# A change to a kernel

A Trainium2 kernel in Tile. Each change is traced through the code before it is run; then its result is given, and at the end why.

## The inputs

From the reference program:

~~~python
D_MODEL = 1024
BATCH = 1
SEQ = 512
DEPTH = 1
GRID_W = 64
CTX_LEN = 256
CONV_CH = 512
CONV_GROUPS = 8
GLA_HEADS = 4
GLA_DK = 64
GLA_DV = 128
GLA_KEY = GLA_HEADS * GLA_DK
GLA_VAL = GLA_HEADS * GLA_DV
GLA_GATE_RANK = 16
GLA_TAU = 16.0
GLA_CHUNK = 16
MIX_WIDTH = CONV_CH + GLA_VAL
OFF_AB = 0
OFF_AC = OFF_AB + CONV_CH
OFF_AX = OFF_AC + CONV_CH
OFF_Q = OFF_AX + CONV_CH
OFF_K = OFF_Q + GLA_KEY
OFF_V = OFF_K + GLA_KEY
OFF_R = OFF_V + GLA_VAL
OFF_GF = OFF_R + GLA_VAL
OFF_GB = OFF_GF + GLA_GATE_RANK
D_PROJ = OFF_GB + GLA_GATE_RANK
N_GROUPS = 4
EXPERTS_PER_GROUP = 4
N_EXPERTS = N_GROUPS * EXPERTS_PER_GROUP
TOP_K_IN_GROUP = 2
D_EXPERT = 512
LN_EPS = 1e-5
RMS_EPS = 1e-6
DEEPNORM_ALPHA = (2.0 * DEPTH) ** 0.25
DEEPNORM_BETA = (8.0 * DEPTH) ** -0.25
kernel_name = "hymba_conv_gla_hmoe_diffusion_layer"
_drawn_inputs = setup_inputs
def setup_inputs(seed: int = 0) -> dict:
    key = jax.random.key(seed)
    ks = jax.random.split(key, 28)
    f32 = jnp.float32
    L, D = DEPTH, D_MODEL
    def nrm(k, shape, s):
        return jax.random.normal(k, shape, f32) * s
    return {
        "x": nrm(ks[0], (BATCH, SEQ, D), 1.0),
        "c": nrm(ks[1], (BATCH, D), 1.0),
        "ctx": nrm(ks[2], (BATCH, CTX_LEN, D), 1.0),
        "c_ctx": nrm(ks[3], (D,), 1.0),
        "ln_in_g": 1.0 + nrm(ks[4], (D,), 0.02),
        "ln_in_b": nrm(ks[5], (D,), 0.02),
        "w_ada": nrm(ks[6], (L, D, 6 * D), D ** -0.5),
        "b_ada": nrm(ks[7], (L, 6 * D), 0.02),
        "w_in": nrm(ks[8], (L, D, D_PROJ), D ** -0.5),
        "conv_w": nrm(ks[9], (L, 3, CONV_CH), 3 ** -0.5),
        "conv_b": nrm(ks[10], (L, CONV_CH), 0.02),
        "gate_w2_fwd": nrm(ks[11], (L, GLA_GATE_RANK, GLA_KEY), GLA_GATE_RANK ** -0.5),
        "gate_b_fwd": nrm(ks[12], (L, GLA_KEY), 0.02),
        "gate_w2_bwd": nrm(ks[13], (L, GLA_GATE_RANK, GLA_KEY), GLA_GATE_RANK ** -0.5),
        "gate_b_bwd": nrm(ks[14], (L, GLA_KEY), 0.02),
        "gla_norm_g": 1.0 + nrm(ks[15], (L, GLA_DV), 0.02),
        "w_out": nrm(ks[16], (L, MIX_WIDTH, D), MIX_WIDTH ** -0.5 * DEEPNORM_BETA),
        "ln1_g": 1.0 + nrm(ks[17], (L, D), 0.02),
        "ln1_b": nrm(ks[18], (L, D), 0.02),
        "router_group_w": nrm(ks[19], (L, D, N_GROUPS), D ** -0.5),
        "router_group_b": nrm(ks[20], (L, N_GROUPS), 0.01),
        "router_expert_w": nrm(ks[21], (L, D, N_EXPERTS), D ** -0.5),
        "router_expert_b": nrm(ks[22], (L, N_EXPERTS), 0.01),
        "expert_w1": nrm(ks[23], (L, N_EXPERTS, D, D_EXPERT), D ** -0.5),
        "expert_w3": nrm(ks[24], (L, N_EXPERTS, D, D_EXPERT), D ** -0.5),
        "expert_w2": nrm(ks[25], (L, N_EXPERTS, D_EXPERT, D), D_EXPERT ** -0.5 * DEEPNORM_BETA),
        "ln2_g": 1.0 + nrm(ks[26], (L, D), 0.02),
        "ln2_b": nrm(ks[27], (L, D), 0.02),
    }
def setup_inputs(seed=0):
    import zlib
    import numpy as np
    out = dict(_drawn_inputs(seed))
    spreads = {}
    factors = {'ctx': 2.789,
     'conv_b': 7.85,
     'gate_b_fwd': 8.0,
     'gate_b_bwd': 8.0,
     'gla_norm_g': 7.885,
     'router_group_b': 23.423,
     'router_expert_b': 22.979,
     'ln2_g': 8.096,
     'ln2_b': 8.78}
    for name, (base, spread) in spreads.items():
        noise = np.random.default_rng([zlib.crc32(name.encode()), seed]).standard_normal(out[name].shape)
        drawn = base * np.exp(spread * noise) if base else spread * noise
        out[name] = jnp.asarray(drawn.astype(out[name].dtype))
    for name, factor in factors.items():
        out[name] = (out[name] * factor).astype(out[name].dtype)
    return out
~~~

## The kernel

This version passes the check below. Parts that the changes do not touch are left out, as marked.

~~~python
import math
from contextlib import ExitStack, contextmanager, nullcontext
import concourse.bass as bass
import concourse.tile as tile
from concourse import mybir
from concourse._compat import with_exitstack
FT = mybir.dt.float32
FR = mybir.dt.float32r
BF = mybir.dt.bfloat16
I32 = mybir.dt.int32
U8 = mybir.dt.uint8
AF = mybir.ActivationFunctionType
OP = mybir.AluOpType
AX = mybir.AxisListType
PSUM = bass.MemoryType.PSUM
P = 128
D = 1024
KC = D // P
T = 512
NT = T // P
CT = 256
NCT = CT // P
GW = 64
NH = 4
DK = 64
DV = 128
C = 64
NCH = T // C
OFF_AB, OFF_AC, OFF_AX, OFF_Q, OFF_K, OFF_V, OFF_R, OFF_GF = 0, 512, 1024, 1536, 1792, 2048, 2560, 3072
DPROJ = 3104
TAU = 16.0
LN_EPS = 1e-5
RMS_EPS = 1e-6
ALPHA = 2.0 ** 0.25
NE, NG, EG = 16, 4, 4
# ... lines 36 to 42 stand in the diff
PR_TOK = 500
STEPS = ["s0 F h0 s1 F y0 h1 s2 F y1 h2 s3 F y2 h3 F y3 F".split()]
WARM0, WARM1, WARM2, WARM4 = 28, 8, 10, 38
def dview(ap, off, pat):
    return bass.AP(tensor=ap.tensor, offset=ap.offset + off, ap=pat)
@with_exitstack
def layer(ctx: ExitStack, tc: tile.TileContext, a, out, dbg=None):
    nc = tc.nc
    V, S, G, PE = nc.vector, nc.scalar, nc.gpsimd, nc.tensor
    const = ctx.enter_context(tc.tile_pool(name="const", bufs=1))
    drp = ctx.enter_context(tc.tile_pool(name="drp", bufs=1, space=bass.MemoryType.DRAM))
    psx = ExitStack()
    ps = psx.enter_context(tc.tile_pool(name="ps", bufs=1, space=PSUM))
    wsp = ctx.enter_context(tc.tile_pool(name="wsp", bufs=1))
    rt = ctx.enter_context(tc.tile_pool(name="rt", bufs=1))
    ph1 = ExitStack()
    sb = ph1.enter_context(tc.tile_pool(name="sb", bufs=1))
    def pmm(w=512, name="mm"):
        return ps.tile([P, w], FT, name=name, tag="mm", bufs=2)
# ... lines 62 to 67 left out
    def p8(shape, dt, name):
        return sb.tile(shape, dt, name=name, tag="p8", bufs=5)
    def h8(shape, dt, name):
        return wsp.tile(shape, dt, name=name, tag="h8", bufs=4)
    def q4(shape, dt, name):
        return sb.tile(shape, dt, name=name, tag="q4", bufs=1)
    def m8(shape, dt, name):
        return wsp.tile(shape, dt, name=name, tag="mw", bufs=2)
    def e8(shape, dt, name):
        return wsp.tile(shape, dt, name=name, tag="ew", bufs=2)
    def gated(ins, dep):
        tc.add_manual_dep(ins.ins, dep.ins.name, mybir.DependencyInfo(mybir.DependencyClass.Sync,
                                                                      mybir.DependencyReason.DATA))
    @contextmanager
    def in_order(*engines, dma=False):
# ... lines 83 to 85 left out
        for e in engines:
            prev = None
            for i in bb.instructions[n0:]:
                if i.engine != e.engine or ("DMA" in type(i).__name__) != dma:
                    continue
                if prev is not None:
# ... lines 92 to 96 left out
    def t2(shape, dt, name):
        return sb.tile(shape, dt, name=name, tag="t2", bufs=4)
    def u2(shape, dt, name):
        return sb.tile(shape, dt, name=name, tag="u2", bufs=2)
    def raw8(shape, name="raw"):
        return wsp.tile(shape, FT, name=name, tag="raw", bufs=4)
    def halves(shape, dt, name, pool=p8):
        n = shape[1] // 2
        parts = [pool([shape[0], n] + shape[2:], dt, f"{name}{i}") for i in range(2)]
        return [parts[k // n][:, k % n] for k in range(2 * n)]
    def mm(o, lhsT, rhs, prio=0, **kw):
        if not prio:
            return PE.matmul(o, lhsT, rhs, **kw)
        with tc.high_priority(prio):
            return PE.matmul(o, lhsT, rhs, **kw)
    def transpose4(pool_tile, srcs, prio=0):
        for j, s in enumerate(srcs):
            if prio:
                with tc.high_priority(prio):
                    PE.transpose(pool_tile[:, j * P:(j + 1) * P], s, ident)
            else:
                PE.transpose(pool_tile[:, j * P:(j + 1) * P], s, ident)
    def warm(n, bank=None):
        o = (bank or pbg)()
        for _ in range(n):
            PE.transpose(o[:, :P], ident, ident)
    class Bank:
        def __init__(self, prio=0):
            self.first, self.prio = None, prio
        def mm(self, o, lhsT, rhs):
            kw = dict(start=self.first is None, stop=False, skip_group_check=True)
            if self.first is None:
                self.first = mm(o, lhsT, rhs, self.prio, **kw)
                return
            with tc.issue_after(self.first.ins):
                mm(o, lhsT, rhs, self.prio, **kw)
    start = ExitStack()
    start.enter_context(in_order(PE, V, S))
    xz = halves([P, NT, D], FT, "xz", m8)
    for i in range(NT):
        nc.sync.dma_start(xz[i], a["x"][0, i * P:(i + 1) * P, :])
    vecs = [t2([P, P], FT, "vecs") for _ in range(2)]
    for v in vecs:
        V.memset(v, 0.0)
    jp = t2([P, P], I32, "jp")
    G.iota(jp, pattern=[[1, P]], base=0, channel_multiplier=-1)
    ident = const.tile([P, P], FT)
    V.tensor_scalar(ident, jp, 0.0, None, op0=OP.is_equal)
# ... lines 145 to 162 left out
    vload(V1B, 8, a["ln1_b"][0])
    sel = sb.tile([P, 32], FT, name="sel")
    V.tensor_reduce(sel, ident.rearrange("p (j q) -> p q j", q=32), axis=AX.X, op=OP.add)
# ... lines 166 to 172 left out
    def ada_load(c0, hf, tile8=None):
# ... lines 174 to 180 left out
    def ada_mm(pa, r, half, prio, q=0, last=True):
# ... lines 182 to 192 left out
        for q, (c0, hf) in enumerate(parts):
# ... lines 194 to 218 left out
        V.tensor_scalar(dst, src, eps, None, op0=OP.add)
        pows.append(G.tensor_tensor(dst, dst, nhalf[:, :dst.shape[1]], op=OP.pow))
    def ln_finish(pool, st, name, keep=False):
        mv = pool.tile([P, 4], FT, name=name + "mv", tag="mvk" if keep else "mv", bufs=4)
        V.bn_aggr(mv[:, 0:2], st)
        rstd_of(mv[:, 2:3], mv[:, 1:2], LN_EPS)
        if not keep:
            ln_bias(mv)
        return mv
    def ln_bias(mv):
        V.scalar_tensor_tensor(mv[:, 3:4], mv[:, 0:1], -1.0, mv[:, 2:3], op0=OP.mult, op1=OP.mult)
    def ln_bn(pool, src, name):
        st = pool.tile([P, 2, 6], FT, name=name + "st", tag="bn", bufs=4)
# ... lines 232 to 239 left out
        S.activation(dst, src, AF.Identity, bias=mv[:, 3:4], scale=mv[:, 2:3])
# ... lines 241 to 265 left out
    def x_transpose(i):
        for h in range(2):
            pt = ptp()
# ... lines 269 to 287 left out
                hi = wsp.tile([P, step, w], FR, name="whi", tag="whi", bufs=4)
                lo = wsp.tile([P, step, w], FR, name="wlo", tag="wlo", bufs=4)
# ... lines 290 to 306 left out
        mm(o, lh, rh, start=first, stop=False)
        mm(o, lh, rl, start=False, stop=False)
        mm(o, ll, rh, start=False, stop=last)
# ... lines 310 to 319 left out
    def dup(dst, src, h0, scale):
        for j in range(2):
            for half in range(2):
                S.activation(dst[half * DK:(half + 1) * DK, h0 + j, :], src[j * DK:(j + 1) * DK, :], AF.Copy,
                             scale=scale)
# ... lines 325 to 334 left out
    pa = [pgl(), pgl()]
# ... lines 336 to 357 left out
    V.tensor_scalar(tri, jp, 0.0, None, op0=OP.is_gt)
    onepi = sb.tile([P, P], FT, name="onepi")
    V.tensor_scalar(onepi, ident, 1.0, None, op0=OP.add)
# ... lines 361 to 368 left out
        V.scalar_tensor_tensor(w_, jp, 0.0, blk, op0=op_, op1=OP.mult)
# ... lines 370 to 386 left out
        for part in range(3):
# ... lines 388 to 393 left out
    pa = [pgl(), pbg()]
# ... lines 395 to 431 left out
    for i in range(NCT):
        with tc.issue_after(ends[V]):
            mv = ln_stats(sb, cz[:, i, :], "c")
        affine(cz[:, i, :], cz[:, i, :], mv)
    zcT_ = m8([P, KC, CT], FT, "zcT")
    for k2 in range(0, KC, 2):
        pt = ptp()
# ... lines 439 to 485 left out
        S.activation(m, pz, AF.Identity, bias=vcol[:, VGB + h:VGB + h + 1])
# ... lines 487 to 491 left out
        V.scalar_tensor_tensor(m, m, 0.0, e, op0=OP.min, op1=OP.subtract)
# ... lines 493 to 516 left out
        exps.append(S.activation(ep, d, AF.Exp, scale=1.0 / TAU))
        exps.append(S.activation(d, d, AF.Exp, scale=-1.0 / TAU))
        V.tensor_tensor(qst[:, h, :], qst[:, h, :], ep, op=OP.mult)
        V.tensor_tensor(kst[:, h, :], kst[:, h, :], d, op=OP.mult)
    for h in range(NH):
        g = logsig_cum(lowC, h, CT, ones_c)
        last = sb.tile([P, 1], FT, name="clast", tag="clast", bufs=2)
        V.tensor_scalar(last[0:DK], g[0:DK, CT - 1:CT], 1.0 / TAU, None, op0=OP.mult)
        V.tensor_scalar(last[DK:P], g[DK:P, 0:1], 1.0 / TAU, None, op0=OP.mult)
        exps.append(S.activation(g, g, AF.Exp, bias=last, scale=-1.0 / TAU))
# ... lines 527 to 536 left out
    for i in range(NCT):
        pt = ptp()
        transpose4(pt, [kcs[:, h, i * P:(i + 1) * P] for h in range(NH)])
        S.copy(kcT[:, i].rearrange("p h d -> p (h d)"), pt)
    st = halves([P, NCH, NH, DV], FT, "st", lambda *z: (m8 if z[2] == "st1" else p8)(*z))
# ... lines 542 to 552 left out
    for i in range(NT):
        pt = ptp()
# ... lines 555 to 585 left out
    def conv(half):
        us, ys = [], []
        if half == 0:
            yl = [sb.tile([P, T], FR, name="yl0", tag=f"low{T}", bufs=1), t2([P, T], FR, "yl0")]
        else:
            y8 = q4([P, 2, T], FR, "yl1")
            yl = [y8[:, 0], y8[:, 1]]
# ... lines 593 to 629 left out
    for _ in conv(0):
# ... lines 631 to 639 left out
    def brow(t, ap1d):
        return nc.sync.dma_start(t, dview(ap1d, 0, [[0, P], [1, D]]))
# ... lines 642 to 663 left out
    def heads(i):
        A, qh = Aq[i]
        po = pgl(512, "po")
# ... lines 667 to 675 left out
        V.tensor_tensor(sq, ov, ov, op=OP.mult)
        ss = sb.tile([P, NH], FT, name="ss", tag="ss", bufs=4)
        V.tensor_reduce(ss, sq, axis=AX.X, op=OP.add)
# ... lines 679 to 684 left out
    def y_out(i):
        ov, tsl = ovs[i], slice(i * P, (i + 1) * P)
        pt = ptp()
# ... lines 688 to 702 left out
    for _ in rest:
# ... lines 704 to 713 left out
    S.activation(l1ga, l1ga, AF.Copy, scale=ALPHA)
# ... lines 715 to 721 left out
    for q, w_ in enumerate((wa, wr)):
        V.tensor_reduce(wsum[:, q], w_[:, :, :20].rearrange("p k c -> p c k"), axis=AX.X, op=OP.add)
    pw = pbg()[:, :40].rearrange("p (q c) -> p q c", q=2)
    mm(pw, onesf, wsum, start=True, stop=True)
# ... lines 726 to 729 left out
    tokd = drp.tile([T + P, D], FT, name="tokd")
    yd = drp.tile([T + P, D], FT, name="yd")
    zero = t2([P, 512], FT, "zero")
    V.memset(zero, 0.0)
    for h in range(2):
        S.dma_start(tokd[T:T + P, h * 512:(h + 1) * 512], zero)
        S.dma_start(yd[T:T + P, h * 512:(h + 1) * 512], zero)
    lg = sb.tile([P, NT, 20], FT, name="lg")
    st1 = sb.tile([P, NT, 3, 6], FT, name="st1")
    plg = [pgl(512, "plg") for _ in range(2)]
    def wout(i, W, q, c0, w):
        sl, wsl = slice(c0, c0 + w), slice(c0 % 512, c0 % 512 + w)
# ... lines 742 to 745 left out
        V.scalar_tensor_tensor(x1[i][:, sl], x1[i][:, sl], ALPHA, t, op0=OP.mult, op1=OP.add)
        V.bn_stats(st1[:, i, q, :], x1[i][:, sl])
    def logits(i, c0, w):
        pt = ptp()
        transpose4(pt, [x1[i][:, c0 + k * P:c0 + (k + 1) * P] for k in range(w // P)])
        xT = t2([P, 4, P], FT, "xT")
        S.copy(xT[:, :w // P].rearrange("p k t -> p (k t)"), pt[:, :w])
        def partial():
            for k in range(c0 // P, (c0 + w) // P):
                j = k % 4
                mm(plg[k // 4][32 * j:32 * (j + 1), i * P:(i + 1) * P], wa[:, k, :], xT[:, k - c0 // P, :],
                   start=True, stop=True)
        return partial
    def norm(i):
        mv = ln_finish(sb, st1[:, i, :3 if i == NT - 1 else 2], "x1")
        lt = sb.tile([P, 20], FT, name="lt", tag="lt", bufs=2)
        V.scalar_tensor_tensor(lt, wsum[:, 0], mv[:, 3:4], wsum[:, 1], op0=OP.mult, op1=OP.add)
        pl = pbg()[:, :32]
        for h in range(2):
            ls = sb.tile([P, P], FT, name="ls", tag="as", bufs=2)
            lsc = S.copy(ls, plg[h][:, i * P:(i + 1) * P])
            mm(pl, ls, sel, PR_TOK, start=h == 0, stop=h == 1)
        lastl = V.scalar_tensor_tensor(lg[:, i, :], pl[:, :20], mv[:, 2:3], lt,
                                       op0=OP.mult, op1=OP.add)
        with tc.issue_after(lsc.ins):
            affine_act(x1[i], x1[i], mv)
        S.dma_start(tokd[i * P:(i + 1) * P, :], x1[i])
        for h in range(2 if i < NT - 2 else 0):
            xg = wsp.tile([P, 512], FT, name="xg", tag="xg", bufs=2)
            cs = slice(h * 512, (h + 1) * 512)
            G.tensor_tensor(xg, x1[i][:, cs], l1ga[:, cs], op=OP.mult)
            nc.sync.dma_start(yd[i * P:(i + 1) * P, cs], xg)
# ... lines 778 to 781 left out
    for n_ in range(len(steps) + 1):
        if n_ < len(steps):
            i, c0, w, q = steps[n_]
            if i == 0:
                W = [None] * KC, [None] * KC
                for kh in (1, 0):
                    r = raw8([P, 4, 512])
                    nc.sync.dma_start(r, dview(a["w_out"], kh * 512 * D + c0, [[D, P], [P * D, 4], [1, 512]]))
# ... lines 790 to 794 left out
            wout(i, W, q, c0, w)
        if n_ > 0:
            i, c0, w, q = steps[n_ - 1]
            lgq.append((logits(i, c0, w), i, q))
        while len(lgq) > (1 if n_ < len(steps) else 0):
# ... lines 800 to 803 left out
    PIECES = [("expert_w1", 0), ("expert_w3", 0), ("expert_w1", 1), ("expert_w3", 1),
              ("expert_w2", 0), ("expert_w2", 1)]
    def piece_src(nm, ev, h):
        src = a[nm][0, ev:ev + 1] if isinstance(ev, int) else a[nm][0, bass.ds(ev, 1)]
        n = src.shape[1] // 2
# ... lines 809 to 811 left out
    wts = {NE + s: [] for s in range(NS)}
    ring = 0
    def ring_tile(shape):
        nonlocal ring
        tag = RING[ring % len(RING)]
        ring += 1
        return raw8(shape) if tag == "raw" else (e8 if tag == "ew" else h8 if tag == "h8" else m8)(shape, FT, "ew")
    def load_piece(e, ev, n):
        nm, h = PIECES[n]
        r = ring_tile([P, 2, 1024] if nm == "expert_w2" else [P, 4, 512])
        d = nc.sync.dma_start(r, piece_src(nm, ev, h))
        wts[e].append(r)
        return d
    def load_first(n):
        while ring < n:
            load_piece(NE + ring // 6, ring // 6, ring % 6)
    load_first(10)
    def rtile(shape, name, dt=FT):
        return rt.tile(shape, dt, name=name)
    NC1 = NE + NS
    w4 = rtile([P, 4], "w4")
    G.iota(w4, pattern=[[-1, 4]], base=4, channel_multiplier=0, allow_small_or_imprecise_dtypes=True)
    i16 = rtile([P, NE], "i16")
# ... lines 835 to 848 stand in the diff
            V.memset(part[R][q * (P // R):(q + 1) * (P // R)], float(q))
    repeat = {}
    for R in (2, 4):
        n = P // R
        t_ = rt.tile([P, R, n], FT, name=f"rep{R}")
        for q in range(R):
            pr = slice(q * n, (q + 1) * n)
            G.tensor_copy(t_[pr], ident[pr, None, pr].to_broadcast([n, R, n]))
        repeat[R] = t_.rearrange("s q i -> s (q i)")
    dum = rtile([P, 2], "dum")
    V.tensor_scalar(dum[:, 0:1], pcol, float(T), None, op0=OP.add)
    V.tensor_scalar(dum[:, 1:2], dum[:, 0:1], -1.0, None, op0=OP.mult)
# ... lines 861 to 863 left out
    NA = 6
    aux = rtile([P, NT, NC1, NA], "aux", BF)
    V.tensor_copy(aux[:, :, :, 0], pcol[:, :, None].to_broadcast([P, NT, NC1]))
    for i in range(NT):
        V.memset(aux[:, i, :, 1], float(i * P))
    V.memset(aux[:, :, :, 2], 1.0)
    def b3(x, n):
        return x[:, :, None].to_broadcast([P, NT, n])
    def argmax1(l, name):
        mx = rtile([P, NT], name + "m")
        V.tensor_reduce(mx, l, axis=AX.X, op=OP.max)
        e = rtile([P, NT, 4], name + "e")
        V.tensor_tensor(e, l, b3(mx, 4), op=OP.is_ge)
        V.tensor_tensor(e, e, w4[:, None, :].to_broadcast([P, NT, 4]), op=OP.mult)
        m2 = rtile([P, NT], name + "k")
        V.tensor_reduce(m2, e, axis=AX.X, op=OP.max)
        V.tensor_tensor(e, e, b3(m2, 4), op=OP.is_equal)
# ... lines 881 to 883 left out
    V.tensor_tensor(sx, lg[:, :, 0:4], b3(gm, 4), op=OP.subtract)
# ... lines 885 to 889 left out
    V.tensor_reduce(sl4, selg.rearrange("p n g j -> p n j g"), axis=AX.X, op=OP.add)
# ... lines 891 to 895 left out
    V.tensor_tensor(dw, m2, m1, op=OP.subtract)
# ... lines 897 to 899 left out
    for c_, o_ in enumerate((o1, o2)):
# ... lines 901 to 903 left out
        oc.append(t.rearrange("p n g j -> p n (g j)"))
    mm_ = rtile([P, NT, NE], "mmb", BF)
    V.tensor_tensor(mm_, oc[0], oc[1], op=OP.add)
# ... lines 907 to 909 left out
    for i in range(NT):
        grp.mm(pp[:, i * NE:(i + 1) * NE], tri, mm_[:, i, :])
        for i2 in range(i):
            grp.mm(pp[:, i * NE:(i + 1) * NE], onb, mm_[:, i2, :])
    for i in range(NT):
        grp.mm(pp[:, NT * NE:(NT + 1) * NE], onb, mm_[:, i, :])
    warm(WARM1)
    pg = rtile([P, NT], "pg")
    V.tensor_reduce(pg, sx, axis=AX.X, op=OP.add)
    V.reciprocal(pg, pg)
    dn = rtile([P, NT], "dn")
    V.tensor_scalar(dn, dw, 1.0, None, op0=OP.add)
    V.reciprocal(dn, dn)
    wc = [rtile([P, NT], "wc0"), rtile([P, NT], "wc1")]
    V.tensor_tensor(wc[0], dn, pg, op=OP.mult)
    V.tensor_tensor(wc[1], wc[0], dw, op=OP.mult)
# ... lines 926 to 928 left out
    V.tensor_tensor(cnt, pp[:, NT * NE:(NT + 1) * NE], e0c, op=OP.subtract)
    V.tensor_scalar(cnt, cnt, 0.0, None, op0=OP.max)
    posr = rtile([P, NT, NC1], "posr")
    wgt = rtile([P, NT, NC1], "wgt")
    tw = rtile([P, NT, NS], "tw")
    V.tensor_tensor(posr[:, :, NE:], pos[:, :, :NS], mm_[:, :, :NS], op=OP.mult)
# ... lines 935 to 938 left out
    def weight_parts(cs, n):
        w, t = wgt[:, :, cs], tt_[:, :, :n]
        V.tensor_copy(aux[:, :, cs, 3], w)
        V.tensor_tensor(t, w, aux[:, :, cs, 3], op=OP.subtract)
        V.tensor_copy(aux[:, :, cs, 4], t)
        V.tensor_tensor(aux[:, :, cs, 5], t, aux[:, :, cs, 4], op=OP.subtract)
    weight_parts(slice(NE, NC1), NS)
    ph1.close()
    psx.close()
    ps2 = ctx.enter_context(tc.tile_pool(name="ps2", bufs=1, space=PSUM))
    mo = ctx.enter_context(tc.tile_pool(name="mo", bufs=1))
    def pt_(name="pt"):
        return ps2.tile([P, 512], FT, name=name, tag="t", bufs=2)
    def pb_(name="pb"):
# ... lines 953 to 963 stand in the diff
    def scatter(o, idx, R):
        G.indirect_dma_start(out=yd.rearrange("t (r w) -> (t r) w", r=R),
                             out_offset=bass.IndirectOffsetOnAxis(ap=idx[:, :1], axis=0),
                             in_=o, in_offset=None, compute_op=OP.add)
    def low_of(lo, src, hi):
        lows.append(V.tensor_tensor(lo, src, hi.bitcast(FT), op=OP.subtract))
    def hl_tiles(n, name):
        return [mo.tile([P, n, P], FR, name=name + x, tag=name + x, bufs=2) for x in "hl"]
    g2x = {}
    class Group:
        def __init__(self, oh, auxj, blocks):
            self.oh, self.auxj = oh, auxj
            self.n = sum(P // R for R, _ in blocks)
            self.blocks = [(Block if R == 1 else SmallBlock)(self, R, o) for R, o in blocks]
        def slots(self):
            n = self.n
            pa = pt_("psl")
            for i in range(NT):
                mm(pa[:n, :NA], self.oh[:, i, :n], self.auxj(i), start=i == 0, stop=i == NT - 1)
            sa = mo.tile([P, 8], FT, name="sa", tag="sa", bufs=8)[:n]
            V.tensor_copy(sa[:, :NA], pa[:n, :NA])
            V.scalar_tensor_tensor(sa[:, 0:1], sa[:, 2:3], dum[:n, 1:2], sa[:, 0:1], op0=OP.mult, op1=OP.add)
            idx = mo.tile([P, 1], I32, name="idx", tag="idx", bufs=8)[:n]
            V.tensor_scalar(idx, sa[:, 0:1], sa[:, 1:2], dum[:n, 0:1], op0=OP.add, op1=OP.add)
            self.g = gxs[ngx[0] % len(gxs)][:n]
            ngx[0] += 1
            kw = dict(bounds_check=T - 1, oob_is_err=False) if ngx[0] > NS else {}
            self.last = G.indirect_dma_start(out=self.g, out_offset=None, in_=tokd,
                                             in_offset=bass.IndirectOffsetOnAxis(ap=idx[:, :1], axis=0), **kw)
            V.tensor_scalar(sa[:, 6:7], sa[:, 3:4], sa[:, 4:5], sa[:, 5:6], op0=OP.add, op1=OP.add)
            self.w = sa[:, 6:7]
            self.idx = idx
            if self.n < P or self.blocks[0].R > 1:
                V.tensor_scalar(sa[:, 7:8], sa[:, 0:1], sa[:, 1:2], dum[:n, 0:1], op0=OP.add, op1=OP.add)
                self.sa = sa
# ... lines 999 to 1001 left out
        def load(self):
# ... lines 1003 to 1006 left out
            else:
                self.xt = mo.tile([P, KC, FIRST], FT, name="xt", tag="xt", bufs=2)
            for hf in range(2):
                pt = pt_()
                gh = self.g[:, hf * 512:(hf + 1) * 512]
                for c in range(4):
                    PE.transpose(pt[:, c * n:(c + 1) * n], gh[:, c * P:(c + 1) * P], ident[:n, :n])
                v = pt[:, :4 * n].rearrange("p (c n) -> p c n", c=4)
                ks = slice(4 * hf, 4 * hf + 4)
                if big:
                    hi, lo = self.X
                    for c in range(4):
# ... lines 1019 to 1021 left out
                        else:
                            S.activation(v[:, c], v[:, c], AF.Identity, bias=B, scale=A)
                    S.copy(hi[:, ks], v)
# ... lines 1025 to 1031 left out
    class Block:
# ... lines 1033 to 1036 left out
        def start(self):
            self.H = [pb_(), pb_()]
# ... lines 1039 to 1043 left out
        def gate(self):
            self.A = hi, lo = hl_tiles(4, "A")
            s_ = mo.tile([P, 512], FT, name="s", tag="s", bufs=2)
            for q in range(2):
                cs = slice(q * 256, (q + 1) * 256)
                S.activation(s_[:, cs], self.H[0][:, cs], AF.Silu)
                V.scalar_tensor_tensor(s_[:, cs], self.H[1][:, cs], self.group.w, s_[:, cs], op0=OP.mult, op1=OP.mult)
                pt = pt_()
                transpose4(pt, [s_[:, q * 256 + o * P:q * 256 + (o + 1) * P] for o in range(2)])
                v = pt[:, :2 * P].rearrange("p (k t) -> p k t", k=2)
                fs = slice(2 * q, 2 * q + 2)
                S.copy(hi[:, fs], v)
                low_of(lo[:, fs], v, hi[:, fs])
        def outputs(self, q, W):
            ah, al = self.A
            if q == 0:
                self.os = [pb_() for n in range(2)]
            for f in (2 * q, 2 * q + 1):
                h_, l_ = W[0][f % 2], W[1][f % 2]
# ... lines 1063 to 1069 stand in the diff
                ns = slice(n * 512, (n + 1) * 512)
                V.tensor_tensor(ob[:, ns], os_[n], g2b[:, ns], op=OP.mult)
            scatter(ob, self.group.idx, 1)
    class SmallBlock:
        def __init__(self, group, R, o):
            self.group, self.R, self.n, self.o = group, R, P // R, o
        def table(self):
            R, n = self.R, self.n
            pr = slice(self.o, self.o + n)
            pa = pt_("ptb")
            mm(pa[:, :2], repeat[R][pr], self.group.sa[pr, 6:8], start=True, stop=True)
            self.w = mo.tile([P, 1], FT, name="wt", tag="wt", bufs=6)
            V.tensor_copy(self.w, pa[:, 0:1])
            self.idx = mo.tile([P, 1], I32, name="idx", tag="idx4", bufs=6)
            V.tensor_scalar(self.idx, pa[:, 1:2], float(R), part[R], op0=OP.mult, op1=OP.add)
        def start(self):
            self.ph = pb_()
        def products(self, c, wts):
# ... lines 1088 to 1090 left out
            for k in range(4):
                for q in range(R):
                    wi, part_ = divmod(q, gw)
                    mm(self.ph[q * n:(q + 1) * n, :w], self.group.xt[:, 4 * c + k, self.o:self.o + n],
                       wts[2 * c + wi][:, k, part_ * w:(part_ + 1) * w],
                       start=c == 0 and k == 0, stop=c == 1 and k == 3)
        def gate(self):
# ... lines 1098 to 1100 left out
            self.at = mo.tile([P, 4, n], FT, name="at", tag="at", bufs=2)
            hs = mo.tile([P, 512], FT, name="hs", tag="s", bufs=2)
            S.copy(hs[:, :m * P], self.ph[:, :m * P])
            sg = mo.tile([P, 4, n], FT, name="sg", tag="sg", bufs=1)
            pt = pt_()
            transpose4(pt, [hs[:, c * P:(c + 1) * P] for c in range(m)])
            v = pt[:, :m * P].rearrange("p (c i g s) -> p i g c s", i=2, g=gw, s=n)
            for g_ in range(gw):
                fs = slice(m * g_, m * g_ + m)
                S.activation(sg[:, fs], v[:, 0, g_], AF.Silu)
                V.tensor_tensor(self.at[:, fs], v[:, 1, g_], sg[:, fs], op=OP.mult)
        def outputs(self, h, w2):
            R, n = self.R, self.n
            ow = D // R
            if h == 0:
                self.po = pb_()
            for f in (2 * h, 2 * h + 1):
# ... lines 1118 to 1133 stand in the diff
        groups, off = [], 0
        while off < cap:
            R = next(R for R in (1, 2, 4) if P // R <= cap - off or R == 4)
            if off % P == 0:
                groups.append([])
            groups[-1].append((R, off % P))
            off += P // R
        return groups
    class Job:
        def __init__(self, cap, ohs, auxj):
            self.groups = [Group(oh, auxj, bs) for oh, bs in zip(ohs, parts_of(cap))]
            blocks = [b for g in self.groups for b in g.blocks]
            self.big = [b for b in blocks if b.R == 1]
            self.small = [b for b in blocks if b.R > 1]
            self.steps = 4 * bool(self.big) + 2 * bool(self.small)
        def slots(self):
            for g in self.groups:
                g.slots()
            self.last = self.groups[-1].last
# ... lines 1153 to 1158 left out
        def hidden(self, wts):
            for b in self.big + self.small:
                b.start()
            for c in range(2):
                for wi in range(2):
                    if self.big:
                        W = split(wts[2 * c + wi], 512)
                        for b in self.big:
                            b.products(c, wi, *W)
                        yield
                if self.small:
                    for b in self.small:
                        b.products(c, wts)
                    yield
# ... lines 1173 to 1179 stand in the diff
                    W = split(wts[4 + q], 1024)
                for f in between[q]() if between else ():
                    pass
                for b in self.big:
                    b.outputs(q, W)
# ... lines 1185 to 1191 stand in the diff
        return [one_hot(lambda i: posr[:, i, j:j + 1], float(b * P), sum(P // R for R, _ in g))
                for b, g in enumerate(parts_of(cap_of(j)))]
    jobs = {}
    def prep(j):
        jobs[j] = Job(cap_of(j), ohs[j], lambda i: aux[:, i, j, :])
        jobs[j].slots()
    seq = [NE + s for s in range(NS)] + ORDER
    ohs = {}
    chain = ExitStack()
    chain.enter_context(in_order(V))
    for g, n in zip(gxs, [FIRST] * NS + [0, 0]):
        gv = g[n:].rearrange("p (k t) -> p k t", t=P)
        S.activation(gv, ident[n:, None, :].to_broadcast([P - n, KC, P]), AF.Copy, scale=0.0)
    for j in seq[:NS]:
        ohs[j] = hots(j)
        warm(WARM2, pt_)
        prep(j)
    warm(WARM4, pt_)
# ... lines 1210 to 1217 left out
    V.tensor_reduce(rk, cmp, axis=AX.X, op=OP.add)
    V.tensor_tensor(pos, pos, e0c[:, None, :].to_broadcast([P, NT, NE]), op=OP.subtract)
    eq_ = mtile([P, NT, NE], "eq")
    def by_rank(c_):
        jr = mtile([P, NT], "jr")
        V.tensor_tensor(tt_, oc[c_], rk[:, None, :].to_broadcast([P, NT, NE]), op=OP.mult)
        V.tensor_reduce(jr, tt_, axis=AX.X, op=OP.add)
        pc = mtile([P, NT], "pc")
        V.tensor_tensor(tt_, oc[c_], pos, op=OP.mult)
        V.tensor_reduce(pc, tt_, axis=AX.X, op=OP.add)
        V.tensor_tensor(eq_, i16[:, None, :].to_broadcast([P, NT, NE]), b3(jr, NE), op=OP.is_equal)
        if c_ == 0:
            V.tensor_tensor(posr[:, :, :NE], eq_, b3(pc, NE), op=OP.mult)
            V.tensor_tensor(wgt[:, :, :NE], eq_, b3(wc[c_], NE), op=OP.mult)
        else:
            V.tensor_tensor(tt_, eq_, b3(pc, NE), op=OP.mult)
            V.tensor_tensor(posr[:, :, :NE], posr[:, :, :NE], tt_, op=OP.add)
# ... lines 1235 to 1237 left out
    for _ in jobs[seq[0]].load():
        pass
    for j in seq[:NS]:
        jobs[j].tables()
    by_rank(1)
    weight_parts(slice(0, NE), NE)
    ohs[seq[NS]] = hots(seq[NS])
    eqr = mtile([P, NE, NE], "eqr")
    V.tensor_tensor(eqr, b_bc, rk[:, None, :].to_broadcast([P, NE, NE]), op=OP.is_equal)
    V.tensor_tensor(cmp, eqr, j_bc, op=OP.mult)
    order = mtile([P, NE], "order", I32)
    with nc.allow_low_precision("small integers"):
        V.tensor_reduce(order, cmp, axis=AX.X, op=OP.add)
    l1g = mo.tile([P, D], FT, name="l1g", tag="ob", bufs=2)
    brow(l1g, a["ln1_g"])
    S.activation(l1g, l1g, AF.Copy, scale=ALPHA)
    for i in range(NT - 2, NT):
        V.tensor_tensor(x1[i], x1[i], l1g, op=OP.mult)
        nc.sync.dma_start(yd[i * P:(i + 1) * P, :], x1[i])
    ohs[seq[NS + 1]] = hots(seq[NS + 1])
    chain.close()
    mark = mo.tile([P, 1], FT, name="mark")
# ... lines 1260 to 1281 stand in the diff
    for _ in jobs[seq[1]].load():
        pass
    prep(seq[NS])
    def some(steps, n):
        def f():
            for _ in range(n):
                if next(steps, steps) is steps:
                    return
                yield
        return f
    for n_, j in enumerate(seq):
        jn, jnn = (seq[n_ + q] if n_ + q < len(seq) else None for q in (1, 2))
        if n_ + 1 >= NS and jn is not None:
            ev = nc.sync.value_load(order[0:1, jn:jn + 1], min_val=0, max_val=NE - 1)
            wts[jn] = []
            for q in range(6):
                load_piece(jn, ev, q)
        rest = range(jobs[j].steps - 1)
        for q in rest:
            if q == rest[-1] and n_ >= NS:
                jobs[j].tables()
            next(run[j])
        if n_ == 0:
            prep(seq[NS + 1])
            g2b = mo.tile([P, D], FT, name="g2b")
            bcast_cols(g2b, 1, pb_)
            for R in (2, 4):
                w = D // R
                t = mo.tile([P, w], FT, name=f"g2x{R}")
                for q in range(R):
                    pr = slice(q * (P // R), (q + 1) * (P // R))
                    S.copy(t[pr, :], g2b[pr, q * w:(q + 1) * w])
                g2x[R] = t
        if jn is not None:
            run[jn] = jobs[jn].hidden(wts[jn])
            next(run[jn])
        with tc.high_priority(PR_SPLIT):
            jobs[j].gate()
        if n_ == 8:
# ... lines 1321 to 1367 stand in the diff
    for j in range(NE):
        V.memset(capr[:, j:j + 1], float(CAPS[j]))
    exc = mtile([P, NE], "exc")
    V.tensor_tensor(cmp, eqr, cnt[:, None, :].to_broadcast([P, NE, NE]), op=OP.mult)
    V.tensor_reduce(exc, cmp, axis=AX.X, op=OP.add)
    V.tensor_tensor(exc, exc, capr, op=OP.subtract)
    nbk = mtile([P, NE], "nbk")
    V.tensor_scalar(nbk, exc, 0.0, None, op0=OP.is_gt)
    for m in range(1, T // P):
        V.scalar_tensor_tensor(nbk, exc, float(m * P), nbk, op0=OP.is_gt, op1=OP.add)
    one16 = mtile([P, NE], "one16")
    V.memset(one16, 1.0)
    endb = mtile([P, NE], "endb")
    V.tensor_tensor_scan(endb, one16, nbk, 0.0, op0=OP.mult, op1=OP.add)
    nfbi = mtile([P, 1], "nfbi", I32)
# ... lines 1383 to 1385 left out
    V.tensor_reduce(fbt[:, :, 0], cmp, axis=AX.X, op=OP.add)
    eqf = mo.tile([P, NE, NE], FT, name="eqf", tag="oh", bufs=4)
    V.tensor_tensor(eqf, j_bc, fbt[:, :, 0][:, :, None].to_broadcast([P, NE, NE]), op=OP.is_equal)
    V.tensor_tensor(endb, endb, nbk, op=OP.subtract)
    V.scalar_tensor_tensor(endb, endb, -float(P), capr, op0=OP.mult, op1=OP.add)
    V.tensor_tensor(cmp, eqf, endb[:, None, :].to_broadcast([P, NE, NE]), op=OP.mult)
    V.tensor_reduce(fbt[:, :, 1], cmp, axis=AX.X, op=OP.add)
# ... lines 1393 to 1396 left out
    fbe = mtile([P, NE], "fbe", I32)
    with nc.allow_low_precision("small integers"):
        V.tensor_reduce(fbe, cmp, axis=AX.X, op=OP.add)
    late.close()
    nfb = nc.values_load(nfbi[0:1, 0:1], min_val=0, max_val=NE)
    with tc.For_i(0, nfb) as it:
        fbc = mo.tile([P, 2], FT, name="fbc")
        V.tensor_copy(fbc, fbt[:, bass.ds(it, 1), :].rearrange("p b c -> p (b c)"))
        eqj = mo.tile([P, NE], FT, name="eqj")
        V.tensor_scalar(eqj, i16, fbc[:, 0:1], None, op0=OP.is_equal)
        eqb = eqj[:, None, :].to_broadcast([P, NT, NE])
        sx_ = mo.tile([P, NT, NE], FT, name="fsx")
        pj = mo.tile([P, NT], FT, name="fpj")
        V.tensor_tensor(sx_, posr[:, :, :NE], eqb, op=OP.mult)
        V.tensor_reduce(pj, sx_, axis=AX.X, op=OP.add)
        ax = mo.tile([P, NT, NA], BF, name="fax")
        V.tensor_copy(ax[:, :, 0:3], aux[:, :, 0, 0:3])
        wp = mo.tile([P, NT], FT, name="fwp")
        for m in range(3, NA):
            V.tensor_tensor(sx_, aux[:, :, :NE, m], eqb, op=OP.mult)
            V.tensor_reduce(wp, sx_, axis=AX.X, op=OP.add)
            V.tensor_copy(ax[:, :, m], wp)
        fev = nc.sync.value_load(fbe[0:1, bass.ds(it, 1)], min_val=0, max_val=NE - 1)
        job = Job(P, [one_hot(lambda i: pj[:, i:i + 1], fbc[:, 1:2], P)], lambda i: ax[:, i, :])
        job.slots()
        wts[-1] = []
        for q in range(6):
            load_piece(-1, fev, q)
        for _ in job.load():
            pass
        for _ in job.hidden(wts[-1]):
# ... lines 1428 to 1434 stand in the diff
        "expert_w2", "ln2_g", "ln2_b"]
def kernel(**inputs):
    import numpy as _np
    import concourse.bacc as _bacc
    import concourse.tile as _tile
    from concourse import mybir as _mybir
    from concourse.bass_utils import run_bass_kernel_spmd as _run
    nc = _bacc.Bacc("TRN2", target_bir_lowering=False, num_devices=1, dynamic_dma_scratch_size=8192)
    arrays, aps = {}, {}
    for name in _INS:
        x = _np.ascontiguousarray(inputs[name])
        arrays[f"in_{name}_dram"] = x
        aps[name] = nc.dram_tensor(f"in_{name}_dram", x.shape, _mybir.dt.from_np(x.dtype), kind="ExternalInput").ap()
    out = nc.dram_tensor("out_0_dram", (1, T, D), FT, kind="ExternalOutput").ap()
# ... lines 1449 to 1452 left out
~~~

## The check

Each version is built for the chip and then run in the instruction-level simulator with its race detector on. The run must end, and the outputs must be finite and agree with the reference within bounds. A version can fail by a data race, a semaphore race, a deadlock, NaN or inf, wrong values, a read of memory that it has not written, or a refusal by the build. The simulator fills memory that was never written with NaN and refuses most reads of bytes that still belong to an earlier tile. Tile gives a tile its slot at its first write; tiles of one tag take their slots in the order in which the code first writes them, while other ready work may be reordered; a deadlock over slots is found when the kernel is built. The race detector takes semaphore waits and drains, with what follows from them, as order. Queue order serves between TensorE's matmuls and transposes, except in the row-tile case below; on another engine it does not order a compute instruction's write after an earlier compute instruction's read, whatever the distance. It also counts as data races, when nothing orders them, two engines on one PSUM bank and 32-partition quadrant, reads included; two matmuls from different row tiles of one tiling mode into one bank and quadrant; and two Pool instructions in which different Q7 cores both read or both write the same 16 partitions, the cores being counted from each operand's start partition. A wait on an engine's compute instruction covers its earlier compute instructions. Most reads of SBUF or PSUM bytes last written under another tensor's name are refused, padding included.

## Change 1, to the kernel above

~~~diff
--- before.py
+++ after.py
@@ -36,7 +36,7 @@
 BIG = 3.0e38
 NS = 2
 FIRST = 96
-CAPS = [192, 160] + [128] * 3 + [96] * 2 + [64] * 3 + [32] * 3 + [31] + [0] * 2
+CAPS = [192, 160] + [128] * 3 + [96] * 2 + [64] * 3 + [32] * 4 + [0] * 2
 ORDER = [10, 5, 4, 6, 11, 3, 1, 2, 8, 7, 0, 9, 12, 13]
 PR_SPLIT = 2000
 PR_ADA = 1000
@@ -835,14 +835,9 @@
     G.iota(i16, pattern=[[1, NE]], base=0, channel_multiplier=0, allow_small_or_imprecise_dtypes=True)
     pcol = rtile([P, 1], "pcol")
     G.iota(pcol, pattern=[[0, 1]], base=0, channel_multiplier=1, allow_small_or_imprecise_dtypes=True)
-    jl = ORDER[-1]
-    RL = next(R for R in (1, 2, 4) if P // R <= CAPS[jl] or R == 4)
-    slotc, part = {}, {}
-    for R in (1, RL):
-        n = P // R
-        t_ = rt.tile([P, R, n], BF, name=f"slot{R}")
-        G.iota(t_, pattern=[[0, R], [1, n]], base=1, channel_multiplier=0, allow_small_or_imprecise_dtypes=True)
-        slotc[R] = t_.rearrange("p r n -> p (r n)")
+    t_ = rt.tile([P, P], BF, name="slot1")
+    G.iota(t_, pattern=[[1, P]], base=1, channel_multiplier=0, allow_small_or_imprecise_dtypes=True)
+    slotc, part = t_, {}
     for R in (2, 4):
         part[R] = rt.tile([P, 1], FT, name=f"part{R}")
         for q in range(R):
@@ -953,11 +948,13 @@
         return ps2.tile([P, 512], FT, name=name, tag="b", bufs=6)
     def mtile(shape, name, dt=FT):
         return mo.tile(shape, dt, name=name)
-    def one_hot(posj, off, n, R=1, oh=None):
+    def oh_tile():
+        return mo.tile([P, NT, P], BF, name="oh", tag="oh", bufs=4)
+    def one_hot(posj, off, n, oh=None):
         if oh is None:
-            oh = mo.tile([P, NT, P], BF, name="oh", tag="oh", bufs=4)
+            oh = oh_tile()
         for i in range(NT):
-            V.tensor_scalar(oh[:, i, :n], slotc[R][:, :n], off, posj(i), op0=OP.add, op1=OP.is_equal)
+            V.tensor_scalar(oh[:, i, :n], slotc[:, :n], off, posj(i), op0=OP.add, op1=OP.is_equal)
         return oh
     gxs = [mo.tile([P, D], FT, name=f"gx{n}") for n in range(4)]
     ngx = [0]
@@ -1063,7 +1060,7 @@
                 for n in range(2):
                     ns = slice(n * 512, (n + 1) * 512)
                     mm3(self.os[n], ah[:, f, :], al[:, f, :], h_[:, ns], l_[:, ns], f == 0, f == 3)
-        def store(self, wide=None):
+        def store(self):
             os_ = self.os
             ob = mo.tile([P, D], FT, name="ob", tag="ob", bufs=2)
             for n in range(2):
@@ -1118,16 +1115,10 @@
                 for q in range(R):
                     mm(self.po[q * n:(q + 1) * n, :ow], self.at[:, f, :], w2[:, f % 2, q * ow:(q + 1) * ow],
                        start=f == 0, stop=f == 3)
-        def store(self, wide=None):
+        def store(self):
             R, n, po = self.R, self.n, self.po
             ow = D // R
-            if wide is not None:
-                for q in range(R):
-                    pr = slice(q * n, (q + 1) * n - 1)
-                    V.scalar_tensor_tensor(wide[pr, q * ow:(q + 1) * ow], po[pr, :ow], self.w[pr], g2x[R][pr],
-                                           op0=OP.mult, op1=OP.mult)
-                return
-            ob = mo.tile([P, ow], FT, name="ob", tag="ob", bufs=2)
+            self.ob = ob = mo.tile([P, ow], FT, name="ob", tag="ob", bufs=2)
             V.scalar_tensor_tensor(ob, po[:, :ow], self.w, g2x[R], op0=OP.mult, op1=OP.mult)
             scatter(ob, self.idx, R)
     def parts_of(cap):
@@ -1173,7 +1164,7 @@
         def gate(self):
             for b in self.big + self.small:
                 b.gate()
-        def outputs(self, wts, wide=None, between=()):
+        def outputs(self, wts, between=()):
             between = list(between)
             for q in range(2):
                 if self.big:
@@ -1185,7 +1176,7 @@
                 for b in self.small:
                     b.outputs(q, wts[4 + q])
             for b in self.big + self.small:
-                b.store(wide)
+                b.store()
     def cap_of(j):
         return FIRST if j >= NE else CAPS[j]
     def hots(j):
@@ -1260,22 +1251,100 @@
     ready = G.memset(mark, 0.0)
     tc.keep_in_program_order(ready)
     load_first(6 * NS)
-    def last_hot():
-        R = RL
-        n, w = P // R, D // R
-        assert CAPS[jl] == n - 1 and R > 1
-        ohl = mo.tile([P, NT, P], FT, name="ohl", tag="ob", bufs=2)
-        one_hot(lambda i: posr[:, i, jl:jl + 1], 0.0, P, R, ohl)
-        V.memset(ohl[:, :, n - 1::n], ALPHA)
-        ohT = mo.tile([P, T], FT, name="ohT", tag="Ah", bufs=2)
-        pt = pt_()
-        transpose4(pt, [ohl[:, i, :] for i in range(NT)])
-        S.copy(ohT, pt)
-        obw = mo.tile([P, D], FT, name="obw", tag="Xl", bufs=2)
-        G.memset(obw, 0.0)
-        for q in range(R):
-            G.dma_start(obw[(q + 1) * n - 1:(q + 1) * n, q * w:(q + 1) * w], dview(a["ln1_b"], q * w, [[0, 1], [1, w]]))
-        return ohT, obw
+    def brows(*tags):
+        rows = []
+        for nm, tag in zip(("ln2_g", "ln2_b", "ln1_b"), tags):
+            t = mo.tile([P, D], FT, name="lrow", tag=tag, bufs=2)
+            G.dma_start(t, dview(a[nm], 0, [[0, P], [1, D]]))
+            rows.append(t)
+        S.activation(rows[2], rows[2], AF.Copy, scale=ALPHA)
+        return rows
+    halfs = [slice(n * 512, (n + 1) * 512) for n in range(2)]
+    def reload():
+        ys = [wsp.tile([P, D], FT, name="y", tag="whi", bufs=4) for i in range(NT)]
+        for i in range(NT):
+            G.dma_start(ys[i], yd[i * P:(i + 1) * P, :])
+        return ys
+    outs = []
+    def norm_out(i, y, rows):
+        l2g, l2b, l1b = rows
+        V.tensor_tensor(y, y, l1b, op=OP.add)
+        st = mo.tile([P, 2, 6], FT, name="yst", tag="yst", bufs=4)
+        for n, ns in enumerate(halfs):
+            V.bn_stats(st[:, n, :], y[:, ns])
+        mv = ln_finish(mo, st, "yf", True)
+        V.scalar_tensor_tensor(y, y, mv[:, 0:1], l2g, op0=OP.subtract, op1=OP.mult)
+        S.activation(y, y, AF.Copy, scale=mv[:, 2:3])
+        V.tensor_tensor(y, y, l2b, op=OP.add)
+        outs.append(nc.sync.dma_start(out[0, i * P:(i + 1) * P, :], y))
+    LAST = 3
+    tail = {}
+    def tail_slots():
+        oh = oh_tile()
+        off = 0
+        for j in seq[-LAST:]:
+            n = sum(P // R for R, _ in parts_of(cap_of(j))[0])
+            for i in range(NT):
+                V.tensor_scalar(oh[:, i, off:off + n], slotc[:, :n], 0.0, posr[:, i, j:j + 1], op0=OP.add,
+                                op1=OP.is_equal)
+            tail[j] = off
+            off += n
+        assert off == P
+        pa = pt_("psl")
+        for i in range(NT):
+            mm(pa[:, :3], oh[:, i, :], aux[:, i, 0, :3], start=i == 0, stop=i == NT - 1)
+        sa = mo.tile([P, 8], FT, name="sa", tag="sa", bufs=8)
+        V.tensor_copy(sa[:, :3], pa[:, :3])
+        V.scalar_tensor_tensor(sa[:, 0:1], sa[:, 2:3], dum[:, 1:2], sa[:, 0:1], op0=OP.mult, op1=OP.add)
+        idx = mo.tile([P, 1], I32, name="idx", tag="idx", bufs=8)
+        V.tensor_scalar(idx, sa[:, 0:1], sa[:, 1:2], dum[:, 0:1], op0=OP.add, op1=OP.add)
+        both = mo.tile([P, 8, P], FT, name="same", tag="Xl", bufs=2)
+        same = [mo.tile([P, 2, P], FT, name="same", tag="Ah", bufs=2), both[:, 0:4], both[:, 4:8]]
+        for t in (same[0], both):
+            V.memset(t, 0.0)
+        for m, j in enumerate(seq[-LAST:]):
+            b, = jobs[j].small
+            assert same[m].shape[1] == b.R
+            pa = pt_("psm")
+            for q in range(b.R):
+                for i in range(NT):
+                    mm(pa[q * b.n:(q + 1) * b.n, :P], oh[:, i, tail[j]:tail[j] + b.n], oh[:, i, :],
+                       start=i == 0, stop=i == NT - 1)
+            for q in range(b.R):
+                S.copy(same[m][q * b.n:(q + 1) * b.n, q, :], pa[q * b.n:(q + 1) * b.n, :P])
+            b.same = same[m]
+        return idx
+    def tail_rows(idx, l1b):
+        y = wsp.tile([P, D], FT, name="yl", tag="wlo", bufs=4)
+        G.indirect_dma_start(out=y, out_offset=None, in_=yd,
+                             in_offset=bass.IndirectOffsetOnAxis(ap=idx[:, :1], axis=0))
+        V.tensor_tensor(y, y, l1b, op=OP.add)
+        return y
+    def tail_first(y):
+        py = [pb_("py") for _ in range(2)]
+        for o, ns in zip(py, halfs):
+            mm(o, ident, y[:, ns], start=True, stop=False, skip_group_check=True)
+        return py
+    def tail_add(py, j, last=False):
+        b, = jobs[j].small
+        w = D // b.R
+        for q in range(b.R):
+            c0 = q * w
+            mm(py[c0 // 512][:, c0 % 512:c0 % 512 + w], b.same[:, q, :], b.ob[:, :w], start=False,
+               stop=last and (c0 + w) % 512 == 0, skip_group_check=True)
+    def tail_out(py, idx, y, rows):
+        l2g, l2b, _ = rows
+        st = mo.tile([P, 2, 6], FT, name="yst", tag="yst", bufs=4)
+        for n in range(2):
+            V.bn_stats(st[:, n, :], py[n])
+        mv = ln_finish(mo, st, "yf", True)
+        for n, ns in enumerate(halfs):
+            V.scalar_tensor_tensor(y[:, ns], py[n], mv[:, 0:1], l2g[:, ns], op0=OP.subtract, op1=OP.mult)
+            V.scalar_tensor_tensor(y[:, ns], y[:, ns], mv[:, 2:3], l2b[:, ns], op0=OP.mult, op1=OP.add)
+        d = G.indirect_dma_start(out=out[0], out_offset=bass.IndirectOffsetOnAxis(ap=idx[:, :1], axis=0),
+                                 in_=y, in_offset=None, bounds_check=T - 1, oob_is_err=False)
+        for o in outs:
+            gated(d, o)
     chain.enter_context(in_order(PE))
     run = {seq[0]: jobs[seq[0]].hidden(wts[seq[0]])}
     next(run[seq[0]])
@@ -1321,47 +1390,36 @@
             mid = lows[-1]
         if n_ + 4 < len(seq):
             ohs[seq[n_ + 4]] = hots(seq[n_ + 4])
-        if n_ == len(seq) - 4:
-            ohT, obw = last_hot()
+        if n_ == len(seq) - 1 - LAST:
+            tidx = tail_slots()
+            rows = brows("Xh", "Xh", "Xl")
+        if n_ == len(seq) - 2:
+            norm_out(1, ys[1], rows)
+            norm_out(2, ys[2], rows)
+            py = tail_first(ty)
+            tail_add(py, seq[-3])
+        if jn is None:
+            tail_add(py, seq[-2])
         if jn is not None:
             between = ()
             if jnn is not None:
                 steps = jobs[jnn].load()
                 between = [some(steps, len(jobs[jnn].groups)), some(steps, 2 * len(jobs[jnn].groups) + 1)]
-            jobs[j].outputs(wts[j], None, between)
+            jobs[j].outputs(wts[j], between)
         if n_ + 4 < len(seq):
             prep(seq[n_ + 4])
+        if n_ == len(seq) - 1 - LAST:
+            ys = reload()
+            ty = tail_rows(tidx, rows[2])
+        if n_ == len(seq) - 3:
+            norm_out(0, ys[0], rows)
+        if n_ == len(seq) - 2:
+            norm_out(3, ys[3], rows)
     chain.close()
-    l2 = ring_tile([P, 2, D])
-    l2g, l2b = l2[:, 0], l2[:, 1]
-    brow(l2g, a["ln2_g"])
-    brow(l2b, a["ln2_b"])
-    def finish():
-        ys = gxs
-        for i in range(NT):
-            nc.sync.dma_start(ys[i], yd[i * P:(i + 1) * P, :])
-        halfs = [slice(n * 512, (n + 1) * 512) for n in range(2)]
-        for i, y in enumerate(ys):
-            st = mo.tile([P, 2, 6], FT, name="yst", tag="yst", bufs=4)
-            py = [pb_("py") for _ in range(2)]
-            for o, ns in zip(py, halfs):
-                mm(o, ident, y[:, ns], start=True, stop=False)
-            for n, ns in enumerate(halfs):
-                mm(py[n], ohT[:, i * P:(i + 1) * P], obw[:, ns], start=False, stop=True)
-                V.bn_stats(st[:, n, :], py[n])
-            mv = ln_finish(mo, st, "yf", True)
-            for o, ns in zip(py, halfs):
-                V.scalar_tensor_tensor(y[:, ns], o, mv[:, 0:1], l2g[:, ns], op0=OP.subtract, op1=OP.mult)
-            for n, ns in enumerate(halfs):
-                if n and i < NT - 1:
-                    S.activation(y[:, ns], y[:, ns], AF.Copy, scale=mv[:, 2:3])
-                    G.tensor_tensor(y[:, ns], y[:, ns], l2b[:, ns], op=OP.add)
-                else:
-                    V.scalar_tensor_tensor(y[:, ns], y[:, ns], mv[:, 2:3], l2b[:, ns], op0=OP.mult, op1=OP.add)
-                nc.sync.dma_start(out[0, i * P:(i + 1) * P, ns], y[:, ns])
     with in_order(V, G):
-        jobs[seq[-1]].outputs(wts[seq[-1]], obw)
-        finish()
+        jobs[seq[-1]].outputs(wts[seq[-1]])
+        tail_add(py, seq[-1], True)
+        tail_out(py, tidx, ty, rows)
     late = ExitStack()
     late.enter_context(tc.issue_after(mid.ins))
     capr = mtile([P, NE], "capr")
@@ -1428,7 +1486,9 @@
             pass
         job.gate()
         job.outputs(wts[-1])
-        finish()
+        rows = brows("Xh", "Xh", "Xl")
+        for i, y in enumerate(reload()):
+            norm_out(i, y, rows)
 _INS = ["x", "c", "ctx", "c_ctx", "ln_in_g", "ln_in_b", "w_ada", "b_ada", "w_in", "conv_w", "conv_b",
         "gate_w2_fwd", "gate_b_fwd", "gate_w2_bwd", "gate_b_bwd", "gla_norm_g", "w_out", "ln1_g", "ln1_b",
         "router_group_w", "router_group_b", "router_expert_w", "router_expert_b", "expert_w1", "expert_w3",
~~~

### Trace

1. The hunks, in order.
- `CAPS[13]` goes from 31 to 32.
- `slotc` becomes one bf16 tile `slot1` holding 1..128; `jl` and `RL` go.
- `oh_tile()` is split out (tag "oh", bufs 4); `one_hot` loses `R`.
- `Block.store`, `SmallBlock.store` and `Job.outputs` lose `wide`; `SmallBlock.store` keeps `self.ob` (tag "ob", bufs 2).
- `last_hot` is replaced by `brows` (tags "Xh", "Xh", "Xl"), `reload` ("whi"), `norm_out`, `tail_slots` ("oh", "t", "sa", "idx", "Xl", "Ah"), `tail_rows` ("wlo"), `tail_first` ("b"), `tail_add`, `tail_out`.
- The main loop calls these at n_ = 12..15; `finish`, `l2` go.
- The dynamic loop calls `brows`, `reload`, `norm_out`.

2. Indices. `seq` is NS + 14 = 16 long. `seq[12:]` = 0, 9, 12, 13. With `LAST = 3` the tail jobs are 9, 12, 13. CAPS[9] = 64 (entries 7..9), CAPS[12] = CAPS[13] = 32 (entries 10..13). `parts_of(64)` gives R = 2, n = 64; `parts_of(32)` gives R = 4, n = 32. Offsets are 0, 64, 96, and `off == P` holds. `same[0]` has 2 rows and the two views of `both` have 4, so the shape assert holds. `jobs[13]` is made by `prep(seq[15])` at n_ = 11, before `tail_slots` at n_ = 12.

3. Operands in `tail_slots`. The `psm` matmuls take bf16 `oh` columns as stationary and write partitions q·n..(q+1)·n, starting at 0/32/64/96. Each group covers its own quadrants with `start=i == 0`; the Trainium skill, page "PSUM — Partial Sum Buffer", says groups in different quadrants of one bank are independent. K = 128 throughout, so one row tile. The `S.copy` input and output share partitions. `same[0]` and `both` are fully memset before the copies, so `b.same[:, q, :]` is written whole.

4. Do tags "Xh"/"Xl" deadlock? They have 2 slots each. At n_ = 12 the job is `seq[12]` = 0, CAPS[0] = 192: a big block and an R = 2 block. Its X tiles are read in `hidden`, traced before `tail_slots`. `both` and `rows[2]` take both "Xl" slots; `rows[0]`, `rows[1]` take both "Xh" slots, until `tail_out`. Later loads are for jobs 12 and 13 (`jnn` at n_ = 12, 13), single small blocks, which by the printed `else` take tag "xt". The `big` test at lines 1003 to 1006 is left out. In the dynamic loop `brows` follows `job.outputs`, after the job's X reads. No cycle shows.

5. Tag "Ah", 2 slots. Job 0's `gate` holds one until its `outputs`; `same[0]` takes the other, free since the last earlier big block (job 2, n_ = 9) finished. No further "Ah" tile is made before the dynamic loop, and `same[0]` is last read at n_ = 14.

6. Tags "whi"/"wlo", 4 slots. `reload()` at n_ = 12 comes after `jobs[0].outputs`, the last `split` of the main loop, as jobs 9, 12, 13 have `big` empty. Four `ys` fill "whi"; `ty` takes one "wlo". All are released by `norm_out` or `tail_out` before the dynamic loop splits again. A [P, D] fp32 tile is 4 KiB; `step` and `w` of the split tiles are left out, so the sum is not formed.

7. Tag "ob", 2 slots. Job 0 stores twice at n_ = 12 (slots a, b). Job 9's `ob` (n_ = 13) takes a and is read by `tail_add(py, seq[-3])` at n_ = 14, traced before job 12's store. Job 12's `ob` takes b, read by `tail_add(py, seq[-2])` at n_ = 15. Job 13's `ob` needs a, released after the n_ = 14 matmuls and job 9's scatter. Every release precedes its next use in program order.

8. Tag "b", 6 banks. At n_ = 14: job 12 `ph` (released by gate), job 13 `ph`, `py` twice, job 12 `po`. At n_ = 15 job 13 `po`. At most five are live, job 9's `po` included only until its store.

9. Accumulation in `py`. `tail_first` writes each whole bank with `start=True`, setting all bits. `tail_add` for R = 2 adds 512 columns to each bank; for R = 4, c0 = 0, 256, 512, 768 add 256 columns each. No other `start=True` lands on these banks. `stop` falls on c0 = 256 and 768 of the last job, one per bank, and `bn_stats` reads after.

10. Values. `reload` and `tail_rows` read `yd` after job 0's scatter in program order, so they hold everything but the three tail jobs. `norm_out` adds `ALPHA·ln1_b`, which the old code added through `obw`. Rows of tokens in tail jobs are written incomplete by `norm_out`, then overwritten by `tail_out`. `same[s, r]` = Σ_t oh[t, tail+s]·oh[t, r] is 1 where slot s and tail row r hold one token, so a token in two tail jobs gets both contributions in both rows. Those two rows are equal, so the repeated index in the final scatter writes equal data; the Trainium skill, page "DMA: Bandwidth & Descriptors", says one writer's data is kept, which is harmless here. Empty slots get index T + p from `dum`; `yd[T:T+P]` is zeroed, so the gather is in bounds and finite, and `bounds_check=T - 1, oob_is_err=False` drops them at the output.

11. Overflow at rank 13. Capacity 32 now equals the slot count, and `capr` is set from `CAPS[j]`, so both agree. The dynamic loop reloads `yd`, which holds all scatters since the tail jobs still call `scatter`, and rewrites every row of `out`.

12. Order on `out`. Four `norm_out` DMAs on sync write disjoint rows. The Pool scatter `d` overlaps them, and `gated(d, o)` adds a Sync edge to each of the four in `outs`. `outs` growing in the later loop has no further reader.

13. Order on `yd`. Job 9's accumulating scatter at n_ = 13 writes `yd` after the five reads of n_ = 12. `yd` is a `drp` tile, so Tile tracks it and makes the scatter wait for those reads. The reads need only slots freed by job 0's matmuls, and `rows` come from DMAs traced earlier on Pool, so the Pool queue is not blocked by later work. `V.tensor_tensor(y, y, l1b)` waits on the gather inside no vector chain, the chain here being `in_order(PE)`.

14. Removed waits. `last_hot`, `l2` and `finish` go with their readers; nothing printed still names `ohT`, `obw`, `jl` or `RL`. One ring slot fewer is taken. The new operands in `norm_out` and `tail_out` start at partition 0, with one PSUM input at most.

15. Weighing. No certain fault was found. The possible ones, in order: a slot cycle through "Xh"/"Xl" if a small load used them, then the overlapping writes to `out`. The riskiest new access is the indirect scatter over rows already written by `norm_out`, closed by `for o in outs: gated(d, o)`. The version is expected to pass.

Verdict before the run: it passes the check (chance of passing: 66 in 100).

### Result

The version passed the check. It also gave the right result on a Trainium2 chip.

## Why change 1 passed

A near version failed with a data race:

~~~text
PsumBankConflict: PSUM bank conflict (core 0): PE WRITE(py_6009) and the earlier PE WRITE(py_6009) both use PSUM bank 2, partitions 0-31, and nothing orders them: the earlier instruction is PE instruction #3173 and engine PE is only synchronized with PE instructions through #3170. PSUM collision: two Tensor Engine matmuls from different row tiles (stationary operands at SBUF partitions 0 and 32, tiling mode 32x128) write the same PSUM bank quadrant (partitions 0-127 and 0-127) without ordering. The PE array runs different row tiles of one tiling mode concurrently; on trn2 this is NRT error 1004 (PSUM_COLLISION) at 4 or more fp32 columns per matmul and silently wrong sums at 1-2 columns.
[cut]
~~~

From that version to this one:

~~~diff
--- before.py
+++ after.py
@@ -1299,7 +1299,11 @@
         idx = mo.tile([P, 1], I32, name="idx", tag="idx", bufs=8)
         V.tensor_scalar(idx, sa[:, 0:1], sa[:, 1:2], dum[:, 0:1], op0=OP.add, op1=OP.add)
-        same = mo.tile([P, LAST, P], FT, name="same", tag="Xl", bufs=2)
+        both = mo.tile([P, 8, P], FT, name="same", tag="Xl", bufs=2)
+        same = [mo.tile([P, 2, P], FT, name="same", tag="Ah", bufs=2), both[:, 0:4], both[:, 4:8]]
+        for t in (same[0], both):
+            V.memset(t, 0.0)
         for m, j in enumerate(seq[-LAST:]):
             b, = jobs[j].small
+            assert same[m].shape[1] == b.R
             pa = pt_("psm")
             for q in range(b.R):
@@ -1307,6 +1311,7 @@
                     mm(pa[q * b.n:(q + 1) * b.n, :P], oh[:, i, tail[j]:tail[j] + b.n], oh[:, i, :],
                        start=i == 0, stop=i == NT - 1)
-            S.copy(same[:, m, :], pa[:, :P])
-            b.same = same[:, m, :]
+            for q in range(b.R):
+                S.copy(same[m][q * b.n:(q + 1) * b.n, q, :], pa[q * b.n:(q + 1) * b.n, :P])
+            b.same = same[m]
         return idx
     def tail_rows(idx, l1b):
@@ -1326,6 +1331,5 @@
         for q in range(b.R):
             c0 = q * w
-            pr = slice(q * b.n, (q + 1) * b.n)
-            mm(py[c0 // 512][:, c0 % 512:c0 % 512 + w], b.same[pr], b.ob[pr, :w], start=False,
+            mm(py[c0 // 512][:, c0 % 512:c0 % 512 + w], b.same[:, q, :], b.ob[:, :w], start=False,
                stop=last and (c0 + w) % 512 == 0, skip_group_check=True)
     def tail_out(py, idx, y, rows):
~~~

The weakest place is `tail_add`, where several matmuls add into one `py` bank. For R = 4, w = 256, so q = 0 and q = 1 (c0 = 0, 256) both write `py[0]` on all 128 partitions.

The near version fed them `b.same[pr], b.ob[pr, :w]` with `pr = slice(q * b.n, (q + 1) * b.n)`. With `b.n` = 32 these are row tiles at partitions 0 and 32, as the message states: "stationary operands at SBUF partitions 0 and 32, tiling mode 32x128". The pair is likely q = 0, 1 of job 12. Job 9 (R = 2, w = 512) puts its two matmuls in different banks.

The rule is in the message and in the Trainium skill, page "PSUM — Partial Sum Buffer", which agree: different row tiles of one tiling mode may not write one bank and quadrant at once, and queue order does not separate them. At 256 columns that means error 1004 on a chip (not run).

This version uses `b.same[:, q, :], b.ob[:, :w]`, 128 partitions from 0, so there is one row tile and TensorE queue order serves. `V.memset(t, 0.0)` and the copy into `same[m][q * b.n:(q + 1) * b.n, q, :]` leave zeros outside block q, so the other blocks of `ob` add nothing.

The trace in hindsight. Steps 1 and 8 misplace calls: `tail_out`, and the `outputs` that makes job 13's `po`, run after the main loop, behind `chain.close()`, not at n_ = 15 inside it. The count of at most five banks still holds. Steps 3, 9 and 10 carried the forecast: `same[0]` and `both` fully memset, one `start=True` per `py` bank, correct sums. The row-tile test was applied only to the `psm` matmuls (step 3). Step 9 never checked the operand partitions in `tail_add`, where the near version failed, and step 15 ranked the scatter onto `out` as riskiest instead.

Step 4 rested on the left-out `big` test, and step 6 on the left-out split shapes. The build and run settle both: no slot cycle on "Xh"/"Xl", and the space fits. The chip run gave right values; whether a scatter index of step 10 repeated in it is not shown.

To carry over. When a change adds several matmuls into one PSUM bank, check the start partition and row count of each one's SBUF operands. Slices such as 0:32 and 32:64 are different row tiles that queue order does not separate, while zero-padded 128-partition operands stay in one tile.
